# A change to a kernel

A Trainium2 kernel in raw Bass. Each change is traced through the code before it is run; then its result is given, and at the end why.

## The inputs

From the reference program:

~~~python
D_MODEL = 1024
BATCH = 1
SEQ = 256
DEPTH = 4
N_MIXERS = 3
N_SSD = (DEPTH + 2) // 3
N_SC = (DEPTH + 1) // 3
N_NA = DEPTH // 3
SSD_EXPAND = 2
SSD_D_INNER = SSD_EXPAND * D_MODEL
SSD_HEAD_DIM = 64
SSD_HEADS = SSD_D_INNER // SSD_HEAD_DIM
SSD_GROUPS = 8
SSD_STATE = 128
SSD_CONV = 5
SSD_CHUNK = 128
SSD_CONV_DIM = SSD_D_INNER + 2 * SSD_GROUPS * SSD_STATE
SSD_IN_DIM = SSD_D_INNER + SSD_CONV_DIM + 2 * SSD_HEADS
DT_MIN = 1e-3
DT_MAX = 1e-1
SC_CONV = 3
GRID_W = 64
NA_HEADS = 16
NA_HEAD_DIM = D_MODEL // NA_HEADS
NA_WIN_ROWS = 8
NA_WIN_COLS = 16
NA_QCOL_BLOCK = 16
NA_KEY_COLS = NA_QCOL_BLOCK + NA_WIN_COLS
FFN_DIM = 4 * D_MODEL
EPS = 1e-5
kernel_name = 'hybrid_ssd_shortconv_natten_encoder'
~~~

The reference program's inputs, by name, type and shape:

~~~text
x: float32 [1, 256, 1024]
ln_mix_g: float32 [4, 1024]
ln_mix_b: float32 [4, 1024]
ln_ffn_g: float32 [4, 1024]
ln_ffn_b: float32 [4, 1024]
ffn_w_in: float32 [4, 1024, 4096]
ffn_w_out: float32 [4, 4096, 1024]
ssd_w_in: float32 [2, 1024, 6208]
ssd_conv_w: float32 [2, 5, 4096]
ssd_conv_b: float32 [2, 4096]
ssd_dt_bias: float32 [2, 2, 32]
ssd_a_log: float32 [2, 2, 32]
ssd_d: float32 [2, 32]
ssd_norm_w: float32 [2, 2048]
ssd_w_out: float32 [2, 2048, 1024]
sc_w_in: float32 [1, 1024, 3072]
sc_conv_w: float32 [1, 3, 1024]
sc_w_out: float32 [1, 1024, 1024]
na_w_qkv: float32 [1, 1024, 3072]
na_rpb: float32 [1, 16, 15, 31]
na_w_out: float32 [1, 1024, 1024]
~~~

## The kernel

This version passes the check below. Parts that the changes do not touch are left out, as marked.

~~~python
from contextlib import ExitStack
import concourse.bass as bass
from concourse import mybir
F32 = mybir.dt.float32
F32R = mybir.dt.float32r
ALU = mybir.AluOpType
ACT = mybir.ActivationFunctionType
AX = mybir.AxisListType
P = 128
D = 1024
SEQ = 256
NT = SEQ // P
# ... lines 13 to 16 left out
FFN = 4 * D
DI = 2 * D
HD = 64
HEADS = DI // HD
G = 8
NST = 128
HPG = HEADS // G
TAPS = 5
CONV_DIM = DI + 2 * G * NST
CT = CONV_DIM // P
GW = DI // G
# ... lines 28 to 31 left out
NAD = D // NAH
# ... lines 33 to 36 left out
KCOLS = 40
# ... lines 38 to 42 left out
COLS = UNIT // KT
RAW = 3
SPLIT = 4
ACTS = 4
# ... lines 47 to 54 stand in the diff
def plan_units(layers):
    units, subs = [], []
    def add(names, kind, j, b):
        names[(kind, b)] = len(units)
        units.append((kind, j, b))
    for i, (kind, j) in enumerate(layers):
# ... lines 61 to 70 stand in the diff
                if g == G - 1:
                    add(names, "z", j, g)
# ... lines 73 to 107 left out
def build(nc, x, ln_mix_g, ln_mix_b, ln_ffn_g, ln_ffn_b, ffn_w_in, ffn_w_out, ssd_w_in, ssd_conv_w,
# ... lines 109 to 129 left out
    with ExitStack() as ctx:
        def sb(name, shape, dt=F32):
            return ctx.enter_context(nc.sbuf_tensor(name, shape, dt))
        def sem(name):
            return ctx.enter_context(nc.semaphore(name))
        raw = sb("raw", [P, RAW, UNIT])
        w_high = sb("w_high", [P, SPLIT, UNIT], F32R)
        w_low = sb("w_low", [P, SPLIT, UNIT], F32R)
        xT = sb("xT", [P, KT, 2, SEQ], F32R)
# ... lines 139 to 145 stand in the diff
        tri_b = sb("ring_b", [P, 3, 512])
        tri_c = sb("ring_c", [P, 3, 512])
# ... lines 148 to 150 left out
        xsT = sb("xsT", [P, 2, 2, SEQ])
        gate = sb("gate", [P, 512])
        sq = sb("square", [P, 512])
        ident = sb("ident", [P, P])
        ones = sb("ones", [P, P])
        prefix = sb("prefix", [P, P])
        suffix = sb("suffix", [P, P])
        ssd_par = sb("ssd_par", [P, n_ssd, TAPS + 2, CT])
        sc_par = sb("sc_par", [P, SC_TAPS, KT])
        dt_bias = sb("dt_bias", [P, n_ssd, 2 * HEADS])
# ... lines 161 to 171 stand in the diff
        half_neg = sb("minus_half", [P, 2])
        att = sb("softmax_stats", [P, 4, 8])
        rows_dram = nc.dram_tensor("cumsum_dram", [n_ssd, 2 * HEADS, SEQ], F32, kind="Internal").ap()
# ... lines 175 to 177 left out
        raw_landed = [sem(f"raw_landed{n}") for n in range(RAW)]
        x_landed = [sem(f"x_landed{t}") for t in range(NT)]
# ... lines 180 to 182 left out
        e_landed = [sem(f"e_landed{n}") for n in range(2)]
        window_landed = [sem(f"window_landed{n}") for n in range(WINDOW_BUFS)]
        out_stored = sem("out_stored")
        w_high_done, w_low_done, w_used = sem("w_high_done"), sem("w_low_done"), sem("w_used")
# ... lines 187 to 190 left out
        xt_high, xt_low = sem("xt_high"), sem("xt_low")
        op_turned, op_high, op_low = sem("op_turned"), sem("op_high"), sem("op_low")
        relu_done, square_done = sem("relu_done"), sem("square_done")
        dt_biased, dt_exp = sem("dt_biased"), sem("dt_exp")
        a_steps, cs_acc, cs_copied, ncs_done = sem("a_steps"), sem("cs_acc"), sem("cs_copied"), sem("ncs_done")
        cs_turned, cs_rows = sem("cs_turned"), sem("cs_rows")
        pad_filled, first_tap, taps_done = sem("pad_filled"), sem("first_tap"), sem("taps_done")
# ... lines 198 to 204 stand in the diff
        qkv_done = sem("qkv_done")
        s_ready, s_biased, s_max, p_done = sem("s_ready"), sem("s_biased"), sem("s_max"), sem("p_done")
        pt_ready, pt_done, o_ready, o_done = sem("pt_ready"), sem("pt_done"), sem("o_ready"), sem("o_done")
        bias_done, prob_zeroed, p_scale = sem("bias_done"), sem("prob_zeroed"), sem("p_scale")
        act_step, dve_step, pool_step = sem("act_step"), sem("dve_step"), sem("pool_step")
        def f(ap):
            return ap.bitcast(F32)
        def spread(ap, dims):
            return bass.AP(ap.tensor, ap.offset, [list(ap.ap[0])] + dims)
        def views(base):
            return base.rearrange("p (a b) -> p a b", a=2)
        flat = E[:, :, :].rearrange("p a b -> p (a b)")
# ... lines 217 to 221 left out
        score_b = [th[:, n, 0:2 * KEYS] for n in range(2)]
        prob_b = [xsT[:, n, :, :].rearrange("p a b -> p (a b)") for n in range(2)]
# ... lines 224 to 230 stand in the diff
        extra = [names[("fi", HEAD_UNITS - 1)] for kind, _, names in subs if kind == "ffn"]
        acc_of = {u: A[k % 2] for k, u in enumerate(u for u in in_units if u not in extra)}
        acc_of.update({u: Y[0][0] for u in extra})
        inner_of = {}
# ... lines 235 to 240 left out
        def load_parameters(engine, j, landed):
# ... lines 242 to 247 left out
            engine.dma_start(dt_bias[:, j, :], ssd_dt_bias[j:j + 1].rearrange("a b c -> a (b c)")
                             .to_broadcast([P, 2 * HEADS])).then_inc(landed, 16)
            engine.dma_start(a_neg[:, j, :], ssd_a_log[j:j + 1].rearrange("a b c -> a (b c)")
                             .to_broadcast([P, 2 * HEADS])).then_inc(landed, 16)
# ... lines 252 to 260 stand in the diff
                    sp.wait_ge(w_low_done, u - RAW + 1)
                dst = raw[:, u % RAW, 0:k * n].rearrange("p (k n) -> p k n", k=k)
                if len(parts) == 1:
                    src = parts[0][0]
                    sp.dma_start(dst[:, 0:k // 2, :], src[:, 0:k // 2, :]).then_inc(raw_landed[u % RAW], 16)
                    sp.dma_start(dst[:, k // 2:k, :], src[:, k // 2:k, :]).then_inc(raw_landed[u % RAW], 16)
# ... lines 267 to 275 left out
        def _(pool):
# ... lines 277 to 291 left out
            own(nc.gpsimd.affine_select(out=suffix[:, :], in_=ones[:, :], compare_op=ALU.is_ge, fill=0.0,
                                        base=0, pattern=[[-1, P]], channel_multiplier=1))
# ... lines 294 to 296 left out
            head = [0]
            def load_gain_bias(s):
# ... lines 299 to 304 stand in the diff
                for t in range(NT):
# ... lines 306 to 308 left out
            for s, (kind, j, names) in enumerate(subs):
                load_gain_bias(s)
                if kind == "ssd":
                    first = group[0]
                    rows = rows_dram[j]
                    pool.wait_ge(rows_stored, 16 * (first // G + 1))
                    def load_decays(g):
# ... lines 316 to 338 stand in the diff
                                                       factors, ALU.mult)
                    def scale_xs(g):
# ... lines 341 to 356 stand in the diff
                        own(nc.gpsimd.tensor_scalar(small[:, 6:8], small[:, 4:6], 1.0 / GW, EPS, ALU.mult, ALU.add))
# ... lines 358 to 376 stand in the diff
                    for n in range(2):
                        ins = nc.gpsimd.memset(prob_b[n], 0.0)
                    ins.then_inc(prob_zeroed, 1)
                    own(nc.gpsimd.memset(win_mask[:, :, :], 0.0))
                    for rho in range(ROWS):
                        v = win_mask[QCOLS * rho:QCOLS * (rho + 1), :, :]
                        for z, c0, c1, sign, base in ((0, 0, 24, 1, -31), (1, 0, KCOLS, 1, -23),
                                                      (0, 0, KCOLS, -1, 46), (1, 16, KCOLS, -1, 38)):
                            part = v[:, z, c0:c1]
                            own(nc.gpsimd.affine_select(out=part, in_=part, compare_op=ALU.is_ge, fill=GONE,
                                                        base=base + sign * c0, pattern=[[sign, c1 - c0]],
                                                        channel_multiplier=sign))
# ... lines 389 to 394 stand in the diff
                            dst = windows[QCOLS * rho:QCOLS * (rho + 1), h % WINDOW_BUFS, :, 0:WINDOW]
                            pool.dma_start(dst, src).then_inc(window_landed[h % WINDOW_BUFS], 16)
# ... lines 397 to 409 left out
        def _(pe):
# ... lines 411 to 417 left out
            def acc_bank(freed_by):
                k = acc_count[0] % 2
                acc_count[0] += 1
                take(("a", k), freed_by)
                return A[k]
            def inner_bank(key, freed_by, ring=(("i", 0), ("i", 1))):
                kind, k = ring[inn_count[0] % len(ring)]
                inn_count[0] += 1
                take((kind, k), freed_by)
                inner_of[key] = {"i": I, "a": A, "y": [Y[t][c] for t in range(NT) for c in range(2)]}[kind][k]
                return inner_of[key]
# ... lines 429 to 459 left out
            def used(mm):
                mm.then_inc(w_used, 1)
# ... lines 462 to 593 left out
            for s, (kind, j, names) in enumerate(subs):
                if kind == "ffn":
                    last = FFN // COLS - 1
                    head_units(s, [names[("fi", b)] for b in range(HEAD_UNITS)])
                    for b in range(HEAD_UNITS, last + 1):
# ... lines 599 to 608 left out
                        if b == MLP_LAG:
                            pe.wait_ge(relu_done, 16 * (s // 2) + HEAD_UNITS)
                        if b >= MLP_LAG:
                            out_unit(s, names[("fo", b - MLP_LAG)], first=(b == MLP_LAG))
                    tail(s, [names[("fo", last + 1 - q)] for q in range(MLP_LAG, 0, -1)])
# ... lines 614 to 620 stand in the diff
                        pe.wait_ge(a_steps, n0 // G + 1)
# ... lines 622 to 632 stand in the diff
                        bank = inner_bank(("cs_rows", j), (cs_rows, n0 // G + 1))
# ... lines 634 to 636 left out
                    def turn_xs(g):
                        m = n0 + g
                        pe.wait_ge(silu_done, silu_count("x", m))
                        bank = inner_bank(("xs", m), (xs_copied, m + 1))
                        for t in range(NT):
                            for c in range(2):
                                mm = nc.tensor.transpose(bank[:, t * GW + c * P:t * GW + (c + 1) * P],
                                                         xsT[:, m % 2, c, t * P:(t + 1) * P], ident[:, :])
                        mm.then_inc(xs_turned, 1)
# ... lines 646 to 670 stand in the diff
                        pe.wait_ge(scaled, m + 1)
                        bank = inner_bank(("op", o), (op_low, o + 1))
                        for c in range(2):
                            for t in range(NT):
# ... lines 675 to 712 stand in the diff
                    n["op"] += G
# ... lines 714 to 809 left out
        def _(act):
# ... lines 811 to 833 left out
            for s, (kind, j, names) in enumerate(subs):
# ... lines 835 to 866 left out
                elif kind == "ssd":
# ... lines 868 to 883 left out
                    def tanh_of(src, scale):
# ... lines 885 to 888 left out
                        nc.scalar.activation(th[:, m % 2, :], src, ACT.Tanh, scale=scale).then_inc(tanh_done, 1)
                    def conv_tanh():
# ... lines 891 to 911 stand in the diff
                        act.wait_ge(gated, m + 1)
                        if m:
                            act.wait_ge(rms_done, m)
                        for t in range(NT):
                            ins = nc.scalar.activation(sq[:, t * GW:(t + 1) * GW], gate[:, t * GW:(t + 1) * GW],
                                                       ACT.Square, accum_out=small[:, 4 + t:5 + t])
                        ins.then_inc(msq_done, 1)
                    def normalise(g):
                        act.wait_ge(rms_done, n0 + g + 1)
                        for t in range(NT):
                            v = gate[:, t * GW:(t + 1) * GW]
                            ins = nc.scalar.activation(v, v, ACT.Copy, scale=small[:, 8 + t:9 + t])
                        ins.then_inc(scaled, 1)
                    def gated_high(g):
                        o = n["op"] + g
                        n["turned"] += 1
                        act.wait_ge(op_turned, n["turned"])
                        dst = operand(o)
                        for c in range(2):
                            ins = nc.scalar.activation(dst[:, c, :], inner_of[("op", o)][:, c * SEQ:(c + 1) * SEQ],
                                                       ACT.Copy, scale=tap(j, TAPS + 1, 2 * g + c))
                        ins.then_inc(op_high, 1)
                    if s == 0:
# ... lines 935 to 937 left out
                        for q in range(n_ssd):
                            ins = nc.scalar.activation(a_neg[:, q, :], a_neg[:, q, :], ACT.Exp)
                        ins.then_inc(a_done, 1)
                        act.wait_ge(par_done, 2 * n_ssd + 1)
# ... lines 942 to 1012 stand in the diff
                    for b in range(5):
                        if b < 4:
# ... lines 1015 to 1017 left out
                            nc.scalar.activation(th[:, b % 2, :], bank[:, :], ACT.Copy).then_inc(sc_c, 1)
# ... lines 1019 to 1095 left out
        def _(dve):
            n = dict.fromkeys(["split", "step", "op", "turned", "grp", "conv", "th", "mlp"], 0)
            V = nc.vector
            def step(ins):
                ins.then_inc(dve_step, 1)
                n["step"] += 1
                return n["step"]
            def after(count):
                dve.wait_ge(dve_step, count)
            def chain(ins):
                after(step(ins))
# ... lines 1107 to 1159 left out
            for s, (kind, j, names) in enumerate(subs):
# ... lines 1161 to 1193 left out
                elif kind == "ssd":
# ... lines 1195 to 1197 left out
                    def time_constants():
# ... lines 1199 to 1209 left out
                        for q in (13, 11, 9, 7, 5, 3):
                            chain(V.scalar_tensor_tensor(out=e, in0=e, scalar=1.0 / q, in1=r2, op0=ALU.add, op1=ALU.mult))
# ... lines 1212 to 1217 stand in the diff
                    def taps(kind, g):
                        c = n["conv"]
# ... lines 1220 to 1235 left out
                    def silu(dst, half_y):
# ... lines 1237 to 1239 left out
                        V.scalar_tensor_tensor(out=dst, in0=th[:, m % 2, :], scalar=1.0, in1=half_y,
                                               op0=ALU.add, op1=ALU.mult).then_inc(silu_done, 1)
                    def gated_low(g):
                        o = n["op"] + g
                        dve.wait_ge(op_high, o + 1)
                        low, high = operand(o)
                        for c in range(2):
                            ins = V.scalar_tensor_tensor(out=low[:, c, :], in0=inner_of[("op", o)][:, c * SEQ:(c + 1) * SEQ],
# ... lines 1248 to 1272 stand in the diff
                    if s == 0:
                        split_to(3)
                        for q in range(n_ssd):
                            dve.wait_ge(par_turned, q + 1)
                            bank = inner_of[("par", q)]
                            V.tensor_scalar(ssd_par[:, q, 0:TAPS + 1, :], bank[:, 0:(TAPS + 1) * CT]
                                            .rearrange("p (a b) -> p a b", b=CT), 0.5, None, ALU.mult).then_inc(par_done, 1)
# ... lines 1280 to 1286 left out
                    def silu_z(g):
                        m = n0 + g
                        bank = result(names[("z", g)])
                        if m >= 3:
                            dve.wait_ge(gated, m - 2)
                        silu(tri_c[:, m % 3, :], bank[:, :])
                    def silu_bc(g, y):
                        m = n0 + g
                        if m >= 2:
                            dve.wait_ge(cb_ready, m - 1)
                        silu(tri_a[:, m % 2, :], y)
                    def silu_x(g, y):
                        m = n0 + g
# ... lines 1300 to 1343 stand in the diff
                elif kind == "conv":
# ... lines 1345 to 1431 left out
~~~

## The check

Each version is built for the chip and then run in the instruction-level simulator with its race detector on. The run must end, and the outputs must be finite and agree with the reference within bounds. A version can fail by a data race, a semaphore race, a deadlock, NaN or inf, wrong values, a read of memory that it has not written, or a refusal by the build. The simulator fills memory that was never written with NaN and refuses most reads of bytes that still belong to an earlier tile.

## Change 1, to the kernel above

~~~diff
--- before.py
+++ after.py
@@ -47,8 +47,9 @@
 HEAD_UNITS = 3
 MLP_LAG = 4
 AHEAD_OF_NORM = {"ffn": (0, 1), "ssd": (2, 3), "conv": (2, 3), "attn": (2, 3)}
-E_HEAD = 768
-E_PART = [(0, 256), (256, 128), (384, 256), (640, 128)]
+E_SIZE = 3072
+E_SLOT = 2 * HPG * SEQ
+TINY = 2.0e-38
 GONE = -3.0e38
 LAYERS = [("ssd", 0), ("conv", 0), ("attn", 0), ("ssd", 1)]
 QKV_ORDER = ("vqk", "qkv")
@@ -61,10 +62,10 @@
         names = {}
         if kind == "ssd":
             for g in range(G + 2):
+                if g == 0:
+                    add(names, "dt", j, 0)
                 if g < G - 1:
                     add(names, "z", j, g)
-                if g == 0:
-                    add(names, "dt", j, 0)
                 if g < G:
                     add(names, "bc", j, g)
                     add(names, "x", j, g)
@@ -139,7 +140,7 @@
         opT = sb("opT", [P, ACTS, 2, 2, SEQ], F32R)
         xs = sb("x_tokens", [P, NT, D])
         gb = sb("ln_gain_bias", [P, 2, D])
-        E = sb("E", [P, 2, HPG * E_HEAD])
+        E = sb("E", [P, 2, E_SIZE])
         ssd_rows = E[0:CT, 0, 0:n_ssd * (TAPS + 2) * P].rearrange("c (j q p) -> c j q p", j=n_ssd, p=P)
         sc_rows = E[0:KT, 1, 0:SC_TAPS * P].rearrange("c (q p) -> c q p", p=P)
         tri_a = sb("ring_a", [P, 3, 512])
@@ -161,11 +162,14 @@
         a_neg = sb("a_neg", [P, n_ssd, 2 * HEADS])
         skip = sb("skip", [P, n_ssd, HEADS])
         dts = sb("dts", [P, NT, 2 * HEADS])
-        dtt = xsT[:, :, :, :].rearrange("p a b c -> p (a b c)")[:, 0:6 * NT * 2 * HEADS].rearrange(
-            "p (q t c) -> p q t c", q=6, t=NT)
+        dtt = xsT[:, :, :, :].rearrange("p a b c -> p (a b c)")[:, 0:8 * NT * 2 * HEADS].rearrange(
+            "p (q t c) -> p q t c", q=8, t=NT)
         cs = sb("cumsum", [P, NT, 2 * HEADS])
         ncs = sb("neg_cumsum", [P, NT, 2 * HEADS])
         csT = sb("cumsum_rows", [2 * HEADS, SEQ])
+        to_end = sb("decay_to_end", [P, NT, HEADS])
+        from_end = sb("decay_from_end", [P, NT, HEADS])
+        own_token = sb("own_token", [P, 2, NT, HPG])
         stats = sb("stats", [P, 2, 6])
         mv = sb("mean_var", [P, 2])
         small = sb("small", [P, 16])
@@ -198,7 +202,10 @@
         tanh_done, silu_done = sem("tanh_done"), sem("silu_done")
         xs_turned, xs_copied = sem("xs_turned"), sem("xs_copied")
         xs_scaled, xs_skip = sem("xs_scaled"), sem("xs_skip")
-        e_masked, e_exp, cb_ready, g_done = sem("e_masked"), sem("e_exp"), sem("cb_ready"), sem("g_done")
+        dt_floor, dt_log, ends_done = sem("dt_floor"), sem("dt_log"), sem("ends_done")
+        e_exp, e_joined, cb_ready, g_done = sem("e_exp"), sem("e_joined"), sem("cb_ready"), sem("g_done")
+        cb_copied, cb_free, own_done = sem("cb_copied"), sem("cb_free"), sem("own_done")
+        off_ready, off_scaled, off_added = sem("off_ready"), sem("off_scaled"), sem("off_added")
         yg_ready, y_added, gated = sem("yg_ready"), sem("y_added"), sem("gated")
         msq_done, rms_done, scaled = sem("msq_done"), sem("rms_done"), sem("scaled")
         sc_c, sc_prod, sc_gated = sem("sc_c"), sem("sc_prod"), sem("sc_gated")
@@ -224,7 +231,15 @@
         probT_b = [conv[:, n, :, :].rearrange("p a b -> p (a b)") for n in range(2)]
         o_b = [gate[:, :], sq[:, :]]
         col0 = (GRID_W - KCOLS, 0)
-        xs_fwd, xs_bwd = tri_a[:, 2, :], tri_b[:, 2, :]
+        xs_end, xs_own = tri_a[:, 2, :], tri_b[:, 2, :]
+        def decay_slot(n):
+            return flat[:, (n % 2) * E_SLOT:(n % 2 + 1) * E_SLOT]
+        e0 = 2 * E_SLOT
+        cross = [flat[:, e0 + n * SEQ:e0 + (n + 1) * SEQ] for n in range(2)]
+        e0 += 2 * SEQ
+        y_off = flat[:, e0:e0 + 512]
+        e0 += 512
+        diag_out = flat[:, e0:e0 + P]
         n_par_dmas = (6, (n_ssd - 1) * 6 + 1)
         out_units = [u for u, (kind, _, _) in enumerate(units) if kind in ("so", "co", "no", "fo")]
         in_units = [u for u in range(len(units)) if u not in out_units]
@@ -252,9 +267,9 @@
             engine.dma_start(skip[:, j, :], ssd_d[j:j + 1].to_broadcast([P, HEADS])).then_inc(landed, 16)
         @block.sync
         def _(sp):
+            for t in range(NT):
+                sp.dma_start(xs[:, t, :], x[0, t * P:(t + 1) * P, :]).then_inc(x_landed[t], 16)
             for u in range(len(units)):
-                if u < NT:
-                    sp.dma_start(xs[:, u, :], x[0, u * P:(u + 1) * P, :]).then_inc(x_landed[u], 16)
                 parts, k, n = weight_parts(u)
                 if u >= RAW:
                     sp.wait_ge(w_high_done, u - RAW + 1)
@@ -299,6 +314,8 @@
                 g_src, b_src = (ln_ffn_g, ln_ffn_b) if s % 2 else (ln_mix_g, ln_mix_b)
                 if s:
                     pool.wait_ge(ln_out, 4 * s)
+                else:
+                    pool.wait_ge(w_used, 2)
                 pool.dma_start(gb[:, 0, :], g_src[s // 2:s // 2 + 1, :].to_broadcast([P, D])).then_inc(gb_landed, 16)
                 pool.dma_start(gb[:, 1, :], b_src[s // 2:s // 2 + 1, :].to_broadcast([P, D])).then_inc(gb_landed, 16)
             def ln_power(s):
@@ -316,23 +333,10 @@
                         n = first + g
                         if n >= 2:
                             pool.wait_ge(yg_ready, n - 1)
-                        slot = E[:, n % 2, :].rearrange("p (h e) -> p h e", h=HPG)
-                        for q, (off, width) in enumerate(E_PART):
-                            back = q in (1, 2)
-                            l0 = P if q == 3 else 0
-                            r0 = (HEADS if back else 0) + g * HPG
-                            src = rows[r0:r0 + HPG, l0:l0 + width]
-                            src = bass.AP(src.tensor, src.offset, [[0, P], [SEQ, HPG], [1, width]])
-                            pool.dma_start(slot[:, :, off:off + width], src).then_inc(e_landed[n % 2], 16)
-                    def mask_decays(g):
-                        n = first + g
-                        pool.wait_ge(e_landed[n % 2], 64 * (n // 2 + 1))
-                        slot = E[:, n % 2, :].rearrange("p (h e) -> p h e", h=HPG)
-                        for q, (off, sign) in enumerate(((0, 1), (256, -1), (384 + P, -1), (640, 1))):
-                            v = slot[:, :, off:off + P]
-                            ins = nc.gpsimd.affine_select(out=v, in_=v, compare_op=ALU.is_ge, fill=GONE, base=0,
-                                                          pattern=[[0, HPG], [sign, P]], channel_multiplier=-sign)
-                        ins.then_inc(e_masked, 1)
+                        for d in range(2):
+                            src = rows[d * HEADS + g * HPG:d * HEADS + (g + 1) * HPG, :]
+                            src = bass.AP(src.tensor, src.offset, [[0, P], [1, HPG * SEQ]])
+                            pool.dma_start(decay_slot(n)[:, d * HPG * SEQ:(d + 1) * HPG * SEQ], src).then_inc(e_landed[n % 2], 16)
                     def times_heads(dst, n, factors):
                         shape = [[GW, NT], [HD, HPG], [1, HD]]
                         return nc.gpsimd.tensor_tensor(spread(dst, shape), spread(tri_b[:, n % 2, :], shape),
@@ -341,16 +345,16 @@
                         n = first + g
                         pool.wait_ge(xs_copied, n + 1)
                         if n:
-                            pool.wait_ge(yg_ready, n)
-                        per_head = [[2 * HEADS, NT], [1, HPG], [0, HD]]
-                        times_heads(xs_fwd, n, spread(dts[:, 0, g * HPG:(g + 1) * HPG], per_head))
-                        c = HEADS + g * HPG
-                        times_heads(xs_bwd, n, spread(dts[:, 0, c:c + HPG], per_head)).then_inc(xs_scaled, 1)
-                    def skip_xs(g):
+                            pool.wait_ge(off_ready, n)
+                        times_heads(xs_end, n, spread(to_end[:, 0, g * HPG:(g + 1) * HPG],
+                                                      [[HEADS, NT], [1, HPG], [0, HD]])).then_inc(xs_scaled, 1)
+                    def own_xs(g):
                         n = first + g
-                        pool.wait_ge(xs_scaled, n + 1)
-                        times_heads(tri_b[:, n % 2, :], n, spread(skip[:, j, g * HPG:(g + 1) * HPG],
-                                                                  [[0, NT], [1, HPG], [0, HD]])).then_inc(xs_skip, 1)
+                        pool.wait_ge(own_done, n + 1)
+                        if n:
+                            pool.wait_ge(off_added, n)
+                        times_heads(xs_own, n, spread(own_token[:, n % 2, 0, :],
+                                                      [[HPG, NT], [1, HPG], [0, HD]])).then_inc(xs_skip, 1)
                     def rms_power(g):
                         n = first + g
                         pool.wait_ge(msq_done, n + 1)
@@ -358,19 +362,13 @@
                         nc.gpsimd.tensor_tensor(small[:, 8:10], small[:, 6:8], half_neg[:, :], ALU.pow).then_inc(rms_done, 1)
                     for g in range(2):
                         load_decays(g)
-                        mask_decays(g)
-                    for g in range(G - 1):
+                    pool.wait_ge(ends_done, first // G + 1)
+                    for g in range(G):
                         scale_xs(g)
-                        if g >= 1:
-                            rms_power(g - 1)
-                            load_decays(g + 1)
-                        skip_xs(g)
-                        if g >= 1:
-                            mask_decays(g + 1)
-                    scale_xs(G - 1)
-                    rms_power(G - 2)
-                    skip_xs(G - 1)
-                    rms_power(G - 1)
+                        own_xs(g)
+                        if g + 2 < G:
+                            load_decays(g + 2)
+                        rms_power(g)
                     group[0] += G
                 if s + 3 < len(subs) and subs[s + 3][0] == "attn":
                     zero = prob_b[0]
@@ -389,6 +387,7 @@
                     def load_window(h):
                         if h >= WINDOW_BUFS:
                             pool.wait_ge(bias_done, h - WINDOW_BUFS + 1)
+                        pool.wait_ge(relu_done, h + 1)
                         for rho in range(ROWS):
                             src = bass.AP(na_rpb.tensor, na_rpb.offset + (h * RPB_R + rho + ROWS) * RPB_C
                                           + WIN_C - 1 + col0[0] - GRID_W + 1, [[1, QCOLS], [8, 2], [1, WINDOW]])
@@ -614,7 +613,7 @@
                 elif kind == "ssd":
                     n0 = n["grp"]
                     n["grp"] += G
-                    head_units(s, [names[("z", 0)], names[("dt", 0)]])
+                    head_units(s, [names[("dt", 0)], names[("z", 0)]])
                     if s == 0:
                         turn_parameters()
                     def cumsum():
@@ -622,11 +621,10 @@
                         bank = inner_bank(("cs", j), (ncs_done, n0 // G + 1))
                         a = dtt[:, 5, :, :]
                         H = HEADS
-                        for t, c, terms in ((0, 0, ((prefix, 0),)), (0, H, ((suffix, 0), (ones, 1))),
-                                            (1, 0, ((ones, 0), (prefix, 1))), (1, H, ((suffix, 1),))):
-                            for i, (m, src) in enumerate(terms):
-                                mm = nc.tensor.matmul(bank[:, t * 2 * H + c:t * 2 * H + c + H], m[:, :], a[:, src, c:c + H],
-                                                      start=(i == 0), stop=(i == len(terms) - 1))
+                        for q, (m, t, c) in enumerate(((prefix, 0, 0), (suffix, 0, H), (prefix, 1, 0), (suffix, 1, H),
+                                                       (ones, 0, 0), (ones, 1, H))):
+                            mm = nc.tensor.matmul(bank[:, q * H:(q + 1) * H], m[:, :], a[:, t, c:c + H],
+                                                  start=True, stop=True)
                         mm.then_inc(cs_acc, 1)
                     def cumsum_rows():
                         pe.wait_ge(cs_copied, n0 // G + 1)
@@ -646,25 +644,31 @@
                     def state_products(g):
                         m = n0 + g
                         pe.wait_ge(silu_done, silu_count("bc", m))
-                        bank = inner_bank(("cb", m), (g_done, m + 1))
+                        bank = inner_bank(("cb", m), (cb_free, m + 1))
                         bc = tri_a[:, m % 2, :]
                         for t in range(NT):
                             mm = nc.tensor.matmul(bank[:, t * SEQ:(t + 1) * SEQ], bc[:, t * P:(t + 1) * P],
                                                   bc[:, SEQ:2 * SEQ], start=True, stop=True)
                         mm.then_inc(cb_ready, 1)
+                    def cross_chunk(g):
+                        m = n0 + g
+                        pe.wait_ge(cb_copied, m + 1)
+                        pe.wait_ge(xs_scaled, m + 1)
+                        bank = inner_bank(("off", m), (off_scaled, m + 1))
+                        for t in range(NT):
+                            mm = nc.tensor.matmul(bank[:, t * GW:(t + 1) * GW], cross[m % 2][:, (1 - t) * P:(2 - t) * P],
+                                                  xs_end[:, (1 - t) * GW:(2 - t) * GW], start=True, stop=True)
+                        mm.then_inc(off_ready, 1)
                     def scan(g):
                         m = n0 + g
                         pe.wait_ge(g_done, m + 1)
-                        pe.wait_ge(xs_scaled, m + 1)
+                        pe.wait_ge(xs_copied, m + 1)
                         bank = inner_bank(("yg", m), (y_added, m + 1))
                         for h in range(HPG):
-                            e = E[:, m % 2, h * E_HEAD:(h + 1) * E_HEAD]
-                            c0, c1 = h * HD, GW + h * HD
-                            for t, terms in ((0, ((0, xs_fwd, c0), (256, xs_bwd, c0), (384, xs_bwd, c1))),
-                                             (1, ((P, xs_fwd, c0), (640, xs_fwd, c1), (384 + P, xs_bwd, c1)))):
-                                for q, (c, v, cv) in enumerate(terms):
-                                    mm = nc.tensor.matmul(bank[:, t * GW + h * HD:t * GW + (h + 1) * HD],
-                                                          e[:, c:c + P], v[:, cv:cv + HD], start=(q == 0), stop=(q == 2))
+                            for t in range(NT):
+                                c = t * GW + h * HD
+                                mm = nc.tensor.matmul(bank[:, c:c + HD], decay_slot(m)[:, h * SEQ + t * P:h * SEQ + (t + 1) * P],
+                                                      tri_b[:, m % 2, c:c + HD], start=True, stop=True)
                         mm.then_inc(yg_ready, 1)
                     def turn_gated(g):
                         m, o = n0 + g, n["op"] + g
@@ -675,38 +679,34 @@
                                 mm = nc.tensor.transpose(bank[:, c * SEQ + t * P:c * SEQ + (t + 1) * P],
                                                          gate[:, t * GW + c * P:t * GW + (c + 1) * P], ident[:, :])
                         mm.then_inc(op_turned, 1)
-                    project(names[("bc", 0)], range(NT))
+                    bank = acc_bank(freed_by("bc"))
+                    features(names[("bc", 0)], bank, range(NT), None, [0])
                     cumsum()
+                    used(features(names[("bc", 0)], bank, range(NT), None, [1]))
                     cumsum_rows()
                     project(names[("x", 0)], range(NT))
-                    for i in range(1, G - 1):
-                        project(names[("z", i)], range(NT))
-                        if i <= 2:
-                            project(names[("bc", i)], range(NT))
+                    for i in range(1, G):
+                        if i < G - 1:
+                            project(names[("z", i)], range(NT))
+                        state_products(i - 1)
                         turn_xs(i - 1)
-                        if i >= 2:
-                            scan(i - 2)
-                        state_products(i - 1)
-                        if i > 2:
-                            project(names[("bc", i)], range(NT))
-                        if i > 2:
-                            turn_gated(i - 2)
+                        project(names[("bc", i)], range(NT))
+                        cross_chunk(i - 1)
+                        scan(i - 1)
                         project(names[("x", i)], range(NT))
-                        if i == 2:
-                            turn_gated(i - 2)
-                        if i >= 2:
-                            out_unit(s, names[("so", i - 2)], first=(i == 2))
-                    project(names[("bc", G - 1)], range(NT))
-                    turn_xs(G - 2)
-                    scan(G - 3)
-                    state_products(G - 2)
-                    project(names[("x", G - 1)], range(NT))
-                    turn_gated(G - 3)
+                        if i < G - 1:
+                            if i >= 2:
+                                out_unit(s, names[("so", i - 2)], first=(i == 2))
+                            turn_gated(i - 1)
                     project(names[("z", G - 1)], range(NT))
-                    scan(G - 2)
+                    turn_gated(G - 2)
+                    state_products(G - 1)
+                    o = n["opu"]
+                    n["opu"] += 1
+                    out_part(s, names[("so", G - 3)], o, False, False, [0])
                     turn_xs(G - 1)
-                    out_unit(s, names[("so", G - 3)], between=lambda: state_products(G - 1))
-                    turn_gated(G - 2)
+                    out_part(s, names[("so", G - 3)], o, False, False, [1]).then_inc(w_used, 1)
+                    cross_chunk(G - 1)
                     scan(G - 1)
                     out_unit(s, names[("so", G - 2)], between=lambda: turn_gated(G - 1))
                     tail(s, [names[("so", G - 1)]])
@@ -891,21 +891,28 @@
                         c = n["conv"] - 1
                         act.wait_ge(taps_done, 2 * (c + 1))
                         tanh_of(conv[:, c % 2, :, :].rearrange("p a b -> p (a b)"), 1.0)
-                    def decays(g, heads):
+                    def decays(g, steps, last=False):
                         m = n0 + g
-                        act.wait_ge(e_masked, m + 1)
-                        for h in heads:
-                            for q, (off, width) in enumerate(E_PART):
-                                col = (HEADS if q in (1, 2) else 0) + g * HPG + h
-                                e = E[:, m % 2, h * E_HEAD + off:h * E_HEAD + off + width]
-                                ins = nc.scalar.activation(e, e, ACT.Exp, bias=ncs[:, q // 2, col:col + 1])
-                        ins.then_inc(e_exp, 1)
-                    early, late = range(HPG // 2), range(HPG // 2, HPG)
+                        act.wait_ge(e_landed[m % 2], 32 * (m // 2 + 1))
+                        for q in steps:
+                            d, h, t = q // (2 * HPG), q // 2 % HPG, q % 2
+                            e = decay_slot(m)[:, q * P:(q + 1) * P]
+                            c = d * HEADS + g * HPG + h
+                            ins = nc.scalar.activation(e, e, ACT.Exp, bias=ncs[:, t, c:c + 1])
+                        if last:
+                            ins.then_inc(e_exp, 1)
+                    def copy_cross(g):
+                        m = n0 + g
+                        act.wait_ge(cb_ready, m + 1)
+                        if m >= 2:
+                            act.wait_ge(off_ready, m - 1)
+                        nc.scalar.activation(cross[m % 2], inner_of[("cb", m)][:, P:P + SEQ], ACT.Copy).then_inc(cb_copied, 1)
                     def copy_xs(g):
                         m = n0 + g
                         act.wait_ge(xs_turned, m + 1)
                         if m >= 2:
-                            act.wait_ge(gated, m - 1)
+                            act.wait_ge(yg_ready, m - 1)
+                            act.wait_ge(xs_skip, m - 1)
                         nc.scalar.activation(tri_b[:, m % 2, :], inner_of[("xs", m)][:, :], ACT.Copy).then_inc(xs_copied, 1)
                     def squares(g):
                         m = n0 + g
@@ -942,71 +949,53 @@
                     def z_tanh(g):
                         bank = result(names[("z", g)])
                         tanh_of(bank[:, :], 0.5)
-                    z_tanh(0)
                     split_to(names[("dt", 0)] + 3)
                     act.wait_ge(dt_biased, mixer + 1)
                     nc.scalar.activation(dtt[:, 1, :, :], dtt[:, 0, :, :], ACT.Abs).then_inc(act_step, 1)
                     n["step"] += 1
                     act.wait_ge(act_step, n["step"])
                     nc.scalar.activation(dtt[:, 2, :, :], dtt[:, 1, :, :], ACT.Exp, scale=-1.0).then_inc(dt_exp, 1)
+                    act.wait_ge(dt_floor, mixer + 1)
+                    nc.scalar.activation(dtt[:, 6, :, :], dtt[:, 7, :, :], ACT.Ln).then_inc(dt_log, 1)
+                    z_tanh(0)
                     split_to(names[("bc", 0)] + 3)
-                    act.wait_ge(cs_copied, mixer + 1)
-                    nc.scalar.activation(ncs[:, :, :], inner_of[("cs", j)][:, 0:NT * 2 * HEADS]
-                                         .rearrange("p (t c) -> p t c", t=NT), ACT.Copy,
-                                         scale=-1.0).then_inc(ncs_done, 1)
+                    act.wait_ge(ncs_done, mixer + 1)
+                    nc.scalar.activation(to_end[:, :, :], to_end[:, :, :], ACT.Exp)
+                    nc.scalar.activation(from_end[:, :, :].rearrange("p t c -> p (t c)"),
+                                         cs[:, :, :].rearrange("p t c -> p (t c)")[:, HEADS:3 * HEADS],
+                                         ACT.Exp).then_inc(ends_done, 1)
+                    start_conv("bc", 0)
                     act.wait_ge(cs_rows, mixer + 1)
                     act.dma_start(rows_dram[j], csT[:, :]).then_inc(rows_stored, 16)
-                    act.wait_ge(ncs_done, mixer + 1)
-                    for kind_of in ("bc", "x"):
-                        start_conv(kind_of, 0)
+                    conv_tanh()
+                    start_conv("x", 0)
+                    conv_tanh()
+                    for i in range(1, G):
+                        if i < G - 1:
+                            z_tanh(i)
+                        copy_cross(i - 1)
+                        copy_xs(i - 1)
+                        if i == 1:
+                            decays(0, range(16), True)
+                        decays(i, range(8))
+                        start_conv("bc", i)
                         conv_tanh()
-                    for i in range(1, G - 1):
-                        z_tanh(i)
-                        if i > 2:
-                            copy_xs(i - 1)
-                            squares(i - 2)
-                            split_to(names[("bc", i)] + 3)
-                            normalise(i - 2)
-                        start_conv("bc", i)
-                        if i > 2:
-                            gated_high(i - 2)
-                        else:
-                            copy_xs(i - 1)
-                        if i <= 2:
-                            decays(i - 1, early)
-                        if i == 2:
-                            decays(1, late)
+                        squares(i - 1)
+                        decays(i, range(8, 12))
+                        normalise(i - 1)
+                        start_conv("x", i)
+                        decays(i, range(12, 16), True)
                         conv_tanh()
-                        if i == 2:
-                            squares(0)
-                            normalise(0)
-                            gated_high(0)
-                        start_conv("x", i)
-                        if i == 1:
-                            decays(0, late)
-                        if i > 1:
-                            decays(i, early)
-                        conv_tanh()
-                        if i > 1:
-                            decays(i, late)
-                    start_conv("bc", G - 1)
-                    copy_xs(G - 2)
-                    conv_tanh()
-                    squares(G - 3)
-                    normalise(G - 3)
-                    start_conv("x", G - 1)
-                    gated_high(G - 3)
-                    conv_tanh()
-                    decays(G - 1, early)
-                    z_tanh(G - 1)
-                    decays(G - 1, late)
+                        split_to(names[("x", i)] + 4)
+                        if i == G - 1:
+                            z_tanh(G - 1)
+                        gated_high(i - 1)
+                    copy_cross(G - 1)
                     copy_xs(G - 1)
-                    squares(G - 2)
-                    normalise(G - 2)
-                    gated_high(G - 2)
-                    split_to(names[("so", G - 1)] + 2)
+                    split_to(names[("so", G - 1)] + 1)
                     squares(G - 1)
                     normalise(G - 1)
+                    split_to(names[("so", G - 1)] + 2)
                     gated_high(G - 1)
                     n["op"] += G
                 elif kind == "conv":
@@ -1212,6 +1201,7 @@
                         chain(V.scalar_tensor_tensor(out=e, in0=e, scalar=1.0, in1=r, op0=ALU.add, op1=ALU.mult))
                         chain(V.tensor_scalar(w1, v, 0.0, None, ALU.max))
                         chain(V.scalar_tensor_tensor(out=dts[:, :, :], in0=e, scalar=2.0, in1=w1, op0=ALU.mult, op1=ALU.add))
+                        V.tensor_scalar(dtt[:, 7, :, :], dts[:, :, :], TINY, None, ALU.max).then_inc(dt_floor, 1)
                         V.scalar_tensor_tensor(out=a, in0=dts[:, :, :], scalar=-1.0,
                                                in1=spread(a_neg[:, j, :], [[0, NT], [1, cols]]),
                                                op0=ALU.mult, op1=ALU.mult).then_inc(a_steps, 1)
@@ -1248,25 +1238,54 @@
                                                          scalar=tap(j, TAPS + 1, 2 * g + c), in1=high[:, c, :],
                                                          op0=ALU.mult, op1=ALU.subtract)
                         ins.then_inc(op_low, 1)
+                    def join_decays(g):
+                        m = n0 + g
+                        dve.wait_ge(e_exp, m + 1)
+                        e = decay_slot(m).rearrange("p (d b l) -> p d b l", d=2, l=P)
+                        V.copy_predicated(e[:, 0, :, :], spread(suffix[:, :].bitcast(mybir.dt.uint32), [[0, 2 * HPG], [1, P]]),
+                                          e[:, 1, :, :]).then_inc(e_joined, 1)
                     def decayed_products(g):
                         m = n0 + g
+                        bank = inner_of[("cb", m)]
                         dve.wait_ge(cb_ready, m + 1)
-                        dve.wait_ge(e_exp, 2 * (m + 1))
-                        slot = E[:, m % 2, :].rearrange("p (h e) -> p h e", h=HPG)
-                        for q, (off, width) in enumerate(E_PART):
-                            l0 = (q // 2) * SEQ + (P if q == 3 else 0)
-                            v = slot[:, :, off:off + width]
-                            ins = V.tensor_tensor(v, v, spread(inner_of[("cb", m)][:, l0:l0 + width],
-                                                               [[0, HPG], [1, width]]), ALU.mult)
-                        ins.then_inc(g_done, 1)
+                        dve.wait_ge(e_joined, m + 1)
+                        v = decay_slot(m)[:, 0:HPG * SEQ].rearrange("p (h t l) -> p h t l", h=HPG, t=NT)
+                        V.tensor_tensor(v, v, spread(bank[:, 0:1], [[0, HPG], [SEQ + P, NT], [1, P]]), ALU.mult).then_inc(g_done, 1)
+                        dve.wait_ge(cb_copied, m + 1)
+                        for t in range(NT):
+                            after(n["step"])
+                            c = t * (SEQ + P)
+                            ins = V.scalar_tensor_tensor(out=diag_out, in0=bank[:, c:c + P], scalar=1.0, in1=ident[:, :],
+                                                         op0=ALU.mult, op1=ALU.mult, accum_out=small[:, 10 + t:11 + t])
+                            if t == 0:
+                                step(ins)
+                        ins.then_inc(cb_free, 1)
+                        dve.wait_ge(cb_free, m + 1)
+                        if m >= 2:
+                            dve.wait_ge(xs_skip, m - 1)
+                        for t in range(NT):
+                            ins = V.scalar_tensor_tensor(out=own_token[:, m % 2, t, :], in0=dts[:, t, g * HPG:(g + 1) * HPG],
+                                                         scalar=small[:, 10 + t:11 + t], in1=skip[:, j, g * HPG:(g + 1) * HPG],
+                                                         op0=ALU.mult, op1=ALU.add)
+                        ins.then_inc(own_done, 1)
+                    def add_cross(g):
+                        m = n0 + g
+                        dve.wait_ge(off_ready, m + 1)
+                        shape = [[GW, NT], [HD, HPG], [1, HD]]
+                        V.tensor_tensor(spread(y_off, shape), spread(inner_of[("off", m)][:, 0:1], shape),
+                                        spread(from_end[:, 0, g * HPG:g * HPG + 1], [[HEADS, NT], [1, HPG], [0, HD]]),
+                                        ALU.mult).then_inc(off_scaled, 1)
+                        dve.wait_ge(off_scaled, m + 1)
+                        dve.wait_ge(xs_skip, m + 1)
+                        V.tensor_tensor(y_off, y_off, xs_own, ALU.add).then_inc(off_added, 1)
                     def gate_scan(g):
                         m = n0 + g
-                        dve.wait_ge(xs_skip, m + 1)
                         if g:
                             dve.wait_ge(op_turned, n["turned"] + 1)
                             n["turned"] += 1
+                        dve.wait_ge(off_added, m + 1)
                         dve.wait_ge(yg_ready, m + 1)
-                        V.tensor_tensor(gate[:, :], tri_b[:, m % 2, :], inner_of[("yg", m)][:, :], ALU.add).then_inc(y_added, 1)
+                        V.tensor_tensor(gate[:, :], y_off, inner_of[("yg", m)][:, :], ALU.add).then_inc(y_added, 1)
                         dve.wait_ge(y_added, m + 1)
                         V.scalar_tensor_tensor(out=gate[:, :], in0=gate[:, :], scalar=0.5, in1=tri_c[:, m % 3, :],
                                                op0=ALU.mult, op1=ALU.mult).then_inc(gated, 1)
@@ -1300,44 +1319,45 @@
                         if m >= 2:
                             dve.wait_ge(xs_turned, m - 1)
                         silu(xsT[:, m % 2, :, :].rearrange("p a b -> p (a b)"), y)
+                    time_constants()
                     silu_z(0)
-                    time_constants()
                     split_to(names[("bc", 0)] + 3)
                     dve.wait_ge(cs_acc, mixer + 1)
-                    V.tensor_copy(cs[:, :, :], inner_of[("cs", j)][:, 0:NT * 2 * HEADS]
-                                  .rearrange("p (t c) -> p t c", t=NT)).then_inc(cs_copied, 1)
+                    sums = inner_of[("cs", j)]
+                    V.tensor_copy(cs[:, :, :], sums[:, 0:NT * 2 * HEADS].rearrange("p (t c) -> p t c", t=NT)).then_inc(cs_copied, 1)
+                    dve.wait_ge(dt_log, mixer + 1)
+                    chain(V.tensor_tensor(ncs[:, :, :], dtt[:, 6, :, :], sums[:, 0:NT * 2 * HEADS]
+                                          .rearrange("p (t c) -> p t c", t=NT), ALU.subtract))
+                    V.tensor_tensor(to_end[:, :, :], spread(ncs[:, 0, 0:1], [[3 * HEADS, NT], [1, HEADS]]),
+                                    sums[:, NT * 2 * HEADS:NT * 3 * HEADS].rearrange("p (t c) -> p t c", t=NT),
+                                    ALU.add).then_inc(ncs_done, 1)
                     dve.wait_ge(cs_turned, mixer + 1)
                     V.tensor_copy(csT[:, :], inner_of[("cs_rows", j)][0:2 * HEADS, 0:SEQ]).then_inc(cs_rows, 1)
                     silu_bc(0, taps("bc", 0))
                     silu_x(0, taps("x", 0))
-                    for i in range(1, G - 1):
-                        silu_z(i)
-                        if i > 2:
-                            gate_scan(i - 2)
-                            decayed_products(i - 1)
+                    dve.wait_ge(ends_done, mixer + 1)
+                    for i in range(1, G):
+                        if i < G - 1:
+                            silu_z(i)
+                        if i == 1:
+                            join_decays(0)
+                        decayed_products(i - 1)
+                        add_cross(i - 1)
                         y = taps("bc", i)
-                        if i > 2:
-                            gated_low(i - 2)
+                        gate_scan(i - 1)
                         silu_bc(i, y)
-                        if i == 2:
-                            gate_scan(0)
-                            decayed_products(1)
-                            gated_low(0)
-                        silu_x(i, taps("x", i))
-                        if i == 1:
-                            decayed_products(0)
-                    silu_bc(G - 1, taps("bc", G - 1))
-                    gate_scan(G - 3)
-                    decayed_products(G - 2)
-                    y = taps("x", G - 1)
-                    gated_low(G - 3)
-                    silu_x(G - 1, y)
-                    silu_z(G - 1)
-                    gate_scan(G - 2)
+                        y = taps("x", i)
+                        join_decays(i)
+                        silu_x(i, y)
+                        split_to(names[("x", i)] + 4)
+                        if i == G - 1:
+                            silu_z(G - 1)
+                        gated_low(i - 1)
                     decayed_products(G - 1)
-                    gated_low(G - 2)
+                    split_to(names[("so", G - 1)] + 1)
+                    add_cross(G - 1)
+                    gate_scan(G - 1)
                     split_to(names[("so", G - 1)] + 2)
-                    gate_scan(G - 1)
                     gated_low(G - 1)
                     n["op"] += G
                     n["turned"] += 1
~~~

### Trace

1. Hunks in order.
- Constants: E becomes two decay slots of 2048 columns plus a tail; TINY is new.
- Unit order: dt comes before z0.
- dtt grows to 8 planes; `to_end`, `from_end` and `own_token` are new.
- Semaphores: e_masked goes; e_joined, cb_copied, cb_free, off_* and others come.
- Views: `xs_end`, `xs_own`, `cross`, `y_off`, `diag_out`.
- SP loads x first; Pool's gain load waits on w_used.
- Pool loads rows with two DMAs per group, stops masking, and scales xs_end and xs_own.
- Windows wait on relu_done.
- PE: chunk-local cumsum, a `cross_chunk` product, fewer scan matmuls, a new order.
- ACT: Exp on unmasked decays, `copy_cross`, Ln of dt.
- DVE: `join_decays`, diagonal sums, `add_cross`, a new order.

2. Sizes. E holds 2·3072 = 6144 columns, as 2·4·768 did. Slots end at 4096, cross at 4608, y_off at 5120, diag_out at 5248. dtt needs 8·2·64 = 1024, exactly xsT's 2·2·256. sc_rows sits at 3072..3456, inside slot 1. Could load_decays(1) overwrite it early? Pool waits rows_stored, which follows cs_rows and cumsum_rows, queued on PE behind `turn_parameters()`. That order closes it.

3. Cumsum. q0..q3 are prefix/suffix per chunk and q4, q5 the totals. `to_end` reads ncs at 0 and 96: forward of chunk 0, backward of chunk 1. The totals are columns 128..192, which match. `from_end` reads cs columns 32..96: backward of chunk 0, forward of chunk 1. For forward, s in chunk 0 and l in chunk 1, the exponent is prefix1[l] + total0 − prefix0[s], which is right.

4. Blocks. The cb bank has s-chunk t at t·256. The decay product spreads with step 384, giving columns 0 and 384, the diagonal blocks. `copy_cross` takes 128..384. For t=0 cross_chunk uses cross columns 128..256 (s chunk 1, l chunk 0) with xs_end's chunk 1. Correct.

5. Join. suffix keeps l ≤ s, so the backward half overwrites there, diagonal included. The lost forward diagonal is dts·diag(CB), which own_token restores along with skip. Values agree. The unmasked triangle can have a positive exponent and may overflow in Exp. In the forward half those entries are overwritten before `decayed_products` reads them; the backward half's are never selected. Inf is possible on the way, depending on A and dt, but does not reach the product. Ln's input is floored by TINY.

6. dt handshake. DVE increments dt_floor inside time_constants, ACT then does Ln and dt_log, then z_tanh(0), and DVE runs silu_z(0) after time_constants. No cycle. silu_x(1) is the first overwrite of planes 4..7, well after DVE waited on dt_log and cs_acc.

7. Pool slots. load_decays(n) for n ≥ 2 waits yg_ready n−1, the scan of n−2. Each group adds 32 to e_landed[n%2]; ACT waits 32·(m//2+1): 32, 32, 64, ..., 128 for m=7. Layer two starts at m=8 with 160. Good. copy_xs waits yg_ready and xs_skip at m−1; xs_end is guarded by off_ready n, xs_own by off_added n. own_token is guarded by xs_skip m−1.

8. PE banks. Two inner banks alternate: cb0 A, xs0 B, off0 A (cb_free 1), yg0 B (xs_copied 1), op0 A (off_scaled 1), cb1 B (y_added 1), xs1 A (op_low 1), off1 B. For i=1, op_low 1 comes from gated_low(0), after gated_high(0) and turn_gated(0), queued before z2. At the end op6 precedes cb7 (y_added 7) and xs7 (op_low 7); gated_low(6) closes DVE's last loop trip. No cycle shows. Unit order is bc7, x7, z7, so5, so6, so7 in both plan and PE. split_to(x+4) asks at most for the use of x_i, which `start_conv("x", i)` already comes after. The bodies of `result` and `split_to` are left out.

9. DVE accumulators. The t=0 diagonal sum is a step, waited on before t=1. t=1 increments cb_free, which DVE waits on before reading small[:, 10:12] as scalars. The same-engine read hazard is covered. Whether columns 10 and 11 have other users lies in omitted lines.

10. Windows. Heads need relu_done up to 16, all supplied by the first ffn. On the printed lines this does not block, and it puts the window DMAs after the ssd block's last E reads.

11. Who reads the cb bank, and when? ACT: `act.wait_ge(cb_ready, m + 1)`, then Copy of `inner_of[("cb", m)][:, P:P + SEQ]`. DVE: `dve.wait_ge(cb_ready, m + 1)`, `dve.wait_ge(e_joined, m + 1)`, then the big tensor_tensor on `bank[:, 0:1]` spread. Only after that comes `dve.wait_ge(cb_copied, m + 1)`. Is the first DVE read ordered against ACT's copy?
 - Trip i=1, m=0: e_joined 1 needs e_exp 1, whose increment is in decays(0), behind copy_cross(0) on the strict FIFO of ACT. Ordered.
 - Trip i=2, m=1: join_decays(1) already ran in trip i=1, from ACT's decays(1) of that trip. At i=2 e_joined is already 2. ACT does z_tanh(2), then copy_cross(1) on cb_ready 2. DVE does silu_z(2), then the product on the same cb_ready 2. silu_z(2) orders DVE only after z_tanh(2), not after copy_cross(1).
 - Middle trip i=4, m=3: e_joined 4 is from trip 3; the same gap.
 - End, m=7: join_decays(7) is in trip 7; copy_cross(7) comes later on ACT, and the product waits only on cb_ready 8 and an old e_joined. Again unordered.

12. Does it matter, both being reads? The Trainium skill's page on PSUM says any two engines on one bank and quadrant at once collide, ScalarE reads with VectorE reads included, even at disjoint columns, and returns wrong data. Both accesses span 128 partitions of one bank. The passing version shared its cs bank in order: ACT's ncs copy waited on `cs_copied`, not on cs_acc. Here the later diagonal sums are ordered by cb_copied; the product is not.

13. Other shared banks: sums are read by DVE alone; op goes ACT then DVE through op_high; off and yg are DVE only. The cb bank is the one exception.

14. Weighing. Arithmetic, slots and bank reuse close. The overflow in the unused triangle stays a lesser risk. The unordered ACT and DVE reads of the cb bank, first at m=1, are the fault met first on the printed lines. The remaining doubt is whether the detector counts two reads. Forecast: a PSUM bank conflict in the first ssd layer's second group.

Verdict before the run: it fails with a data race (chance of passing: 36 in 100).

### Result

The version produced NaN or inf.

~~~text
NonfiniteError: dt.float32@E_set+512:[[6144, 128], [1, 128]]_acted has 720 nonfinite elements, 4.39453125%
~~~

## Trying a fix

The message names an activation output at column 512 of `E`, 128 columns wide, with 720 of 16384 values not finite. Column 512 is slot 0, step q=4 of `decays`: forward, head 2, chunk 0. The row holds cs[l]; the bias is log dt − cs[s]. For l < s the part cs[l] − cs[s] is positive, and where the sum is large enough Exp overflows. Step 5 saw this but held it harmless because `join_decays` overwrites it; the check looks at Exp's own output. The change set it off by dropping `mask_decays`. A repair has to lower both unused triangles, forward l < s and backward l > s, before Exp. Masking after it is too late, and joining earlier fails because the two directions have different biases. The patch also mends steps 11 and 12's separate hazard on the cb bank by waiting on `cb_copied` earlier.

~~~diff
--- before.py
+++ after.py
@@ -204,4 +204,5 @@
         xs_scaled, xs_skip = sem("xs_scaled"), sem("xs_skip")
         dt_floor, dt_log, ends_done = sem("dt_floor"), sem("dt_log"), sem("ends_done")
+        e_masked = sem("e_masked")
         e_exp, e_joined, cb_ready, g_done = sem("e_exp"), sem("e_joined"), sem("cb_ready"), sem("g_done")
         cb_copied, cb_free, own_done = sem("cb_copied"), sem("cb_free"), sem("own_done")
@@ -338,4 +339,13 @@
                             src = bass.AP(src.tensor, src.offset, [[0, P], [1, HPG * SEQ]])
                             pool.dma_start(decay_slot(n)[:, d * HPG * SEQ:(d + 1) * HPG * SEQ], src).then_inc(e_landed[n % 2], 16)
+                    def mask_decays(g):
+                        n = first + g
+                        pool.wait_ge(e_landed[n % 2], 32 * (n // 2 + 1))
+                        e = decay_slot(n).rearrange("p (d b l) -> p d b l", d=2, l=P)
+                        for d, sign in ((0, 1), (1, -1)):
+                            v = e[:, d, :, :]
+                            ins = nc.gpsimd.affine_select(out=v, in_=v, compare_op=ALU.is_ge, fill=GONE, base=0,
+                                                          pattern=[[0, 2 * HPG], [sign, P]], channel_multiplier=-sign)
+                        ins.then_inc(e_masked, 1)
                     def times_heads(dst, n, factors):
                         shape = [[GW, NT], [HD, HPG], [1, HD]]
@@ -363,4 +373,6 @@
                     for g in range(2):
                         load_decays(g)
+                    for g in range(2):
+                        mask_decays(g)
                     pool.wait_ge(ends_done, first // G + 1)
                     for g in range(G):
@@ -370,4 +382,6 @@
                             load_decays(g + 2)
                         rms_power(g)
+                        if g + 2 < G:
+                            mask_decays(g + 2)
                     group[0] += G
                 if s + 3 < len(subs) and subs[s + 3][0] == "attn":
@@ -894,5 +908,5 @@
                     def decays(g, steps, last=False):
                         m = n0 + g
-                        act.wait_ge(e_landed[m % 2], 32 * (m // 2 + 1))
+                        act.wait_ge(e_masked, m + 1)
                         for q in steps:
                             d, h, t = q // (2 * HPG), q // 2 % HPG, q % 2
@@ -1250,7 +1264,7 @@
                         dve.wait_ge(cb_ready, m + 1)
                         dve.wait_ge(e_joined, m + 1)
+                        dve.wait_ge(cb_copied, m + 1)
                         v = decay_slot(m)[:, 0:HPG * SEQ].rearrange("p (h t l) -> p h t l", h=HPG, t=NT)
                         V.tensor_tensor(v, v, spread(bank[:, 0:1], [[0, HPG], [SEQ + P, NT], [1, P]]), ALU.mult).then_inc(g_done, 1)
-                        dve.wait_ge(cb_copied, m + 1)
                         for t in range(NT):
                             after(n["step"])
~~~

Every kept exponent is at most log dt, and every other entry becomes GONE, so Exp gives a finite value. `mask_decays(g + 2)` follows `rms_power(g)`, which needs only `squares(g)` of trip g+1, while ACT first needs that mask in trip g+2; no cycle forms. The `cb_copied` wait moves ahead of no work that ACT's copy needs. What remains is the left-out users of `small` columns 10 and 11 and faults the first message may have hidden. Chance of passing: 77 in 100.

The patched version passed the check.

The run confirms that lowering the unused triangles before Exp ends the overflow (the inputs to Exp were finite before too, but too large); no run tested the `cb_copied` move alone, and the patched version was not run on a chip. The patch cures the fault but takes back the change's dropping of Pool masks. "joining earlier fails" and "has to lower both unused triangles" are too strong: adding backward minus forward `ncs` to the backward half allows a join before Exp in `join_decays`.

## Why change 1 failed

The stated check fails a version on NaN or inf, and the run showed that this holds for an intermediate that a later select discards. The earlier kernel's `affine_select` with `fill=GONE` stood before Exp and protected these triangles. By the code, forward infs are overwritten by `copy_predicated` and unselected backward ones are never multiplied, so this fault likely harms only the checker's verdict; on a chip, not run.

The trace in hindsight. Step 5 met the overflow: "Inf is possible on the way, depending on A and dt, but does not reach the product." It weighed no magnitude: over up to 127 steps, a sum needs only about 0.7 per step to reach 88, and a little more to make up for a negative log dt.

Step 14 then ranked the bank conflict as met first. `decays(0, range(16), True)` runs in trip i = 1, whereas step 11's own unordered pair begins at m = 1, in trip i = 2. Column 512 lies in slot 0, which all even groups share, so the message does not say which group overflowed; if it was group 0, the overflow came before that pair. Step 14 also called the overflow "a lesser risk", and the verdict forecast a data race where the check reported nonfinite values.

The gap in step 11 is real in the printed lines: the product waited on `cb_ready` and an old `e_joined`. By the PSUM page of the Trainium skill such reads collide, but no run shows it here. In the patched version `dve.wait_ge(cb_copied, m + 1)` precedes the product.

To carry over. When a change moves a triangle mask from before an Exp to after it, bound the exponent on the discarded side, because a check that rejects inf on the way sees it before the select removes it.
